# A change to a kernel

A Trainium2 kernel in raw Bass. Each change is traced through the code before it is run; then its result is given, and at the end why.

## The inputs

From the reference program:

~~~python
D_MODEL = 1024
BATCH = 1
SEQ = 128
DEPTH = 2
DEC_BATCH = 1
DEC_SEQ = 256
PAST_LEN = 128
GRID_W = 64
N_MIXERS = 2
N_HY = (DEPTH + 1) // 2
N_RG = DEPTH // 2
HY_ORDER = 2
HY_SHORT = 3
FILTER_BANDS = 16
FILTER_EMB = 1 + 2 * FILTER_BANDS
FILTER_HIDDEN = 64
FILTER_EPS = 1e-6
MIN_DECAY = math.log(1e-2) / 0.3
MAX_DECAY = math.log(1e-2) / 1.5
D_RNN = D_MODEL
RG_BLOCK = 256
RG_NBLOCKS = D_RNN // RG_BLOCK
RG_CONV = 4
RG_C = 8.0
N_EXPERTS = 16
N_GROUPS = 4
EXPERTS_PER_GROUP = N_EXPERTS // N_GROUPS
TOP_K = 2
D_EXPERT = 1024
MOE_BLOCK = 128
NORM_EPS = 1e-6
kernel_name = 'hybrid_hyena_rglru_moe_diffusion_step'
~~~

The reference program's inputs, by name, type and shape:

~~~text
x_prompt: float32 [1, 128, 1024]
x_sample: float32 [1, 256, 1024]
state_rglru: float32 [1, 1, 2, 1024]
c: float32 [1, 1024]
c_ctx: float32 [1024]
ada_w: float32 [2, 1024, 6144]
ada_b: float32 [2, 6144]
norm_mix: float32 [2, 1024]
norm_moe: float32 [2, 1024]
norm_final: float32 [1024]
hy_w_in: float32 [1, 1024, 3072]
hy_b_in: float32 [1, 3072]
hy_conv_w: float32 [1, 3, 3072]
hy_conv_b: float32 [1, 3072]
hy_f_w1: float32 [1, 33, 64]
hy_f_b1: float32 [1, 64]
hy_f_freq: float32 [1, 64]
hy_f_w2: float32 [1, 64, 64]
hy_f_b2: float32 [1, 64]
hy_f_w3: float32 [1, 64, 4096]
hy_f_skip: float32 [1, 2, 1024]
hy_w_out: float32 [1, 1024, 1024]
hy_b_out: float32 [1, 1024]
rg_w_in: float32 [1, 1024, 2048]
rg_b_in: float32 [1, 2048]
rg_conv_w: float32 [1, 4, 1024]
rg_conv_b: float32 [1, 1024]
rg_wa: float32 [1, 2, 4, 256, 256]
rg_ba: float32 [1, 2, 1024]
rg_wx: float32 [1, 2, 4, 256, 256]
rg_bx: float32 [1, 2, 1024]
rg_lambda: float32 [1, 2, 1024]
rg_w_out: float32 [1, 1024, 1024]
rg_b_out: float32 [1, 1024]
router_w: float32 [1024, 16]
router_bias: float32 [16]
moe_w1: float32 [2, 16, 1024, 1024]
moe_w3: float32 [2, 16, 1024, 1024]
moe_w2: float32 [2, 16, 1024, 1024]
~~~

## The kernel

This version passes the check below. Parts that the changes do not touch are left out, as marked.

~~~python
from contextlib import ExitStack
import collections
import math
import numpy as np
import concourse.bass as bass
from concourse import mybir
F32 = mybir.dt.float32
BF16 = mybir.dt.bfloat16
I32 = mybir.dt.int32
ALU = mybir.AluOpType
ACT = mybir.ActivationFunctionType
AX = mybir.AxisListType.X
P = 128
D = 1024
KD = D // P
CTX, LAT, GRID = 128, 256, 64
N = CTX + LAT
NT = N // P
# ... lines 19 to 29 left out
NX = (N - BASE) // EXTRA
# ... lines 31 to 177 left out
def program(nc, A, y_prompt, y_sample, new_state):
    where, (pool, pool_order, pool_count) = plan(), pool_plan()
    with ExitStack() as ctx:
# ... lines 181 to 183 left out
        def S(name):
            if name not in sems:
                sems[name] = ctx.enter_context(nc.semaphore(name))
            return sems[name]
        halves = sb("halves", [P, SLOTS * WORDS])
        ring = halves[:, 0:SLOTS * WORDS].rearrange("p (s w) -> p s w", s=SLOTS)
        xc = sb("xc", [P, KD, N])
        h = sb("h", [P, NT, D])
        acc = halves[:, ACC_AT:ACC_AT + NT * D]
        hT = sb("hT", [P, KD * N])
        misc = sb("misc", [P, KD * N])
# ... lines 195 to 204 left out
        pre = sb("pre", [P, 2, N])
        rw = sb("rw", [P, KD, 32])
        small = sb("small", [P, 100])
        PS = ctx.enter_context(nc.psum_tensor("PS", [P, 8, HALF], F32))
# ... lines 209 to 235 left out
        lags = halves[:, W_AT + 6656:W_AT + 6656 + 2 * N]
        zf = [halves[:, W_AT + 2048 * hh:W_AT + 2048 * hh + 4 * N].rearrange("p (b n) -> p b n", b=4) for hh in range(2)]
# ... lines 238 to 241 left out
        stack = sb("stack", [P, 2, N])
# ... lines 243 to 259 left out
        gpT = cut(hT, 1600, N)
# ... lines 261 to 263 left out
        streams = ((0, slice(0, CTX)), (1, slice(CTX, N)))
# ... lines 265 to 268 left out
        Xgpick = cut(misc, 1184, NT * P).rearrange("p (t r) -> p t r", t=NT)
        Xxg = cut(misc, 1568, 256)
        XxT = cut(misc, 1824, 256).rearrange("p (c m) -> p c m", m=P)
        XgpT = cut(misc, 2080, N)
# ... lines 273 to 379 left out
                    load_expert(4, 0, 0, ("o_mm", 16))
                    load_expert(5, 0, 0, ("o_mm", 16))
                    load_expert(1, 1, 1, ("o_mm", 16))
                    load_expert(2, 1, 1, ("o_mm", 16))
                sp.wait_ge(S("route"), before("route", l) + 1)
                load_first_two(0, 2)
                load_last(1, 1)
                with sp.Fori(1, NE // UNROLL - 1) as group:
                    for r in range(UNROLL):
                        e = group * UNROLL + r
                        load_first_two(1 - r, e + 1)
                        load_last(r, e)
                load_first_two(1, NE - 1)
                load_last(0, NE - 2)
                load_last(1, NE - 1)
        @block.scalar
        def _(act):
            a = nc.scalar
            act.dma_start(VT[:, :, :], A["vectors"]).then_inc(S("v_in"), 16)
            act.dma_start(cst[:, 0:NEARLY], A["cst"][:, 0:NEARLY]).then_inc(S("ones_in"), 16)
            act.dma_start(window, A["window"]).then_inc(S("win_in"), 16)
            act.dma_start(lags, A["lag"]).then_inc(S("lag_in"), 16)
            act.dma_start(cst[:, NEARLY:NKEPT], A["cst"][:, NEARLY:NKEPT]).then_inc(S("cst_in"), 16)
            act.dma_start(hyena_cst, A["cst"][:, NKEPT:NCOL]).then_inc(S("hyena_in"), 16)
            act.dma_start(rw[:, :, :], A["router_cols"]).then_inc(S("rw_in"), 16)
            act.wait_ge(S("v_in"), 16)
            a.activation(pre[:, 0, 0:16], cond, ACT.Sigmoid).then_inc(S("c_sig"), 1)
            def emptied(key, dst):
                u = pool[key][0]
                act.wait_ge(S("pl_mm"), u + 1)
                a.activation(dst, PS[:, 3 + u % 5, 0:dst.shape[1]], ACT.Copy).then_inc(S("pl_act"), 1)
            def argument(i, parts):
                act.wait_ge(S("f_mm"), i + 1)
                act.wait_ge(S("f_fb"), i + 1)
                a.activation(f_arg[0:parts, :], PS[0:parts, 1, 0:N], ACT.Identity, bias=f_bias[0:parts, :],
                             scale=fcols[0:parts, 1:2]).then_inc(S("f_arg"), 1)
            def sine(i, parts, dst):
                act.wait_ge(S("f_red"), i + 1)
                a.activation(dst, f_arg[0:parts, :], ACT.Sin).then_inc(S("f_sin"), 1)
            def squares(tag, ks, sem=None, value=0):
                for n, k in enumerate(ks):
                    if sem is not None:
                        act.wait_ge(S(sem), value + n)
                    a.activation(h_ch[:, k, :], xc[:, k, :], ACT.Square).then_inc(S("sq"), 1)
            argument(0, 64)
            sine(0, 64, f_h1)
            argument(1, P)
            sine(1, P, stack[:, 0, :])
            act.wait_ge(S("f_sin"), 2)
            a.activation(stack[0:64, 1, :], stack[0:64, 0, :], ACT.Copy)
            a.activation(stack[64:P, 1, :], stack[64:P, 0, :], ACT.Copy, scale=-1.0).then_inc(S("f_stack"), 1)
            def norm_root(tag):
                act.wait_ge(S("ss_mm"), tag + 1)
                a.activation(rs, PS[:, NORM_BANK[tag], 0:96], ACT.Sqrt, bias=eps, scale=1.0 / D).then_inc(S("rms"), 1)
            def modulate(tag):
                l = tag // 2
                sh = SH2 if tag % 2 else SH1
                act.wait_ge(S("modA"), tag + 1)
                for k in range(BY_ACT):
                    act.wait_ge(S("nrm"), before("nrm", tag) + k + 1)
                    for s, cs in streams:
                        ins = a.activation(hT3[:, k, cs], hT3[:, k, cs], ACT.Identity,
                                           bias=MOD[:, l, 8 * sh + k, s:s + 1], scale=MODA[:, tag, k, s:s + 1])
                    ins.then_inc(S("hT_act"), 1)
            def table(function):
                a.activation(small[:, 99:100], eps, function).then_inc(S("table"), 1)
            def norm(tag, sem, value):
                if tag:
                    table(ACT.Sqrt)
                squares(tag, NORM_ORDER[tag], sem, value)
                norm_root(tag)
                modulate(tag)
            def expert_layer(l):
                with act.Fori(0, NE // UNROLL) as group:
                    for r in range(UNROLL):
                        e = group * UNROLL + r
                        extra = act.value_load(counts_i[0:1, bass.ds(e, 1)], min_val=0, max_val=NX)
                        done = act.value_load(counts_i[0:1, NE:][0:1, bass.ds(e, 1)], min_val=0, max_val=2 * LAYERS * NX)
                        act.wait_ge(S("w1_mm"), before("w1_mm", l) + e + 1)
                        a.activation(hid, PS[:, 2, :], ACT.Sigmoid).then_inc(S("sig"), 1)
                        with act.If(extra > 0):
                            with act.Fori(0, extra) as j:
                                n = done + j
                                act.wait_ge(S("x_gpT_mm"), n + 1)
                                a.activation(XgpT, PS[:, 7, 0:N], ACT.Copy).then_inc(S("x_gpT"), 1)
                                act.wait_ge(S("x_xT_mm"), n + 1)
                                a.activation(XxT, PS[:, 1, 0:256].rearrange("p (c m) -> p c m", m=P), ACT.Copy) \
                                    .then_inc(S("x_xT"), 1)
                                act.wait_ge(S("x_w1_mm"), X_BEGUN + n + 1)
                                a.activation(Xhid, PS[:, 4, 0:256], ACT.Sigmoid).then_inc(S("x_sig"), 1)
                                act.wait_ge(S("x_hT_mm"), n + 1)
                                a.activation(XhidT, PS[:, 0, 0:256].rearrange("p (c m) -> p c m", m=P), ACT.Copy) \
                                    .then_inc(S("x_hT"), 1)
                        act.wait_ge(S("hidT_mm"), before("hidT_mm", l) + e + 1)
                        a.activation(hidT, PS[:, 2, :].rearrange("p (c m) -> p c m", m=P), ACT.Copy) \
                            .then_inc(S("hidT"), 1)
                        if r:
                            with act.If(group < NE // UNROLL - 1):
                                for i, bank in enumerate(TOKEN_BANKS):
                                    act.wait_ge(S("xT_mm"), before("xT_mm", l) + 2 * group + i + 3)
                                    a.activation(xT[:, i, :, :], PS[:, bank, :].rearrange("p (c m) -> p c m", m=P), ACT.Copy) \
                                        .then_inc(S("xT"), 1)
                        if r:
                            act.wait_ge(S("gpT_mm"), before("gpT_mm", l) + group + 1)
                            act.wait_ge(S("c_mm"), SPREAD + before("c_mm", l) + 8 * group)
                            a.activation(gpT, PS[:, 3, 0:N], ACT.Copy).then_inc(S("gpT"), 1)
            def spectrum(i):
                for ft in (0, 2):
                    for r in range(2):
                        emptied(("K", i, ft, r), spec[i][r][:, ft, :])
            def filter_abs(i):
                act.wait_ge(S("pl_dve"), pool["rows", i, NT - 1, 1][2])
                if i:
                    act.wait_ge(S("pl_mm"), pool["sums", i - 1][0] + 1)
                a.activation(fab, fb, ACT.Abs).then_inc(S("f_abs"), 1)
                a.activation(f_abs[i // 2], fa, ACT.Abs).then_inc(S("f_abs"), 1)
            def ada_rows(g):
                act.wait_ge(S("ada_mm"), 8 * g + 8)
                if g:
                    act.wait_ge(S("pl_mm"), pool["mod", g - 1][0] + 1)
                a.activation(RG, PS[:, 2, :], ACT.Copy).then_inc(S("rows_ev"), 1)
            def in_tile(ct):
                act.wait_ge(S("in_mm0"), ct + 1)
                if ct >= 2:
                    act.wait_ge(S("cv_done0"), ct - 1)
                a.activation(pre[:, ct % 2, :], PS[:, ct % 2, 0:N], ACT.Identity,
                             bias=VT[:, 0, HB + ct:HB + ct + 1]).then_inc(S("in_ev0"), 1)
                act.wait_ge(S("in_ev0"), ct + 1)
                dst = (acc_ch, h_ch, misc3)[ct // 8][:, ct % 8, :]
                a.activation(dst, pre[:, ct % 2, :], ACT.Identity, bias=VT[:, 0, HCB + ct:HCB + ct + 1],
                             scale=VT[:, 0, HW + 24 + ct:HW + 25 + ct]).then_inc(S("cv_mid0"), 1)
            def skip(i):
                n, hh = i // 2, i % 2
                act.wait_ge(S("pl_mm"), pool["z", i, NT - 1][0] + 1)
                for b in range(4):
                    ct = 4 * hh + b
                    a.activation(zf[hh][:, b, :], zf[hh][:, b, :], ACT.Copy,
                                 scale=half_skip[:, 8 * n + ct:8 * n + ct + 1]).then_inc(S("zs"), 1)
            def z_rows(i):
                for t in range(NT):
                    emptied(("z", i, t), z_tok[:, t, :])
            def mixer0():
                act.wait_ge(S("x_in"), 16)
                squares(0, NORM_ORDER[0])
                norm_root(0)
                filter_abs(0)
                spectrum(0)
                ada_rows(0)
                filter_abs(1)
                spectrum(1)
                modulate(0)
                for ct in range(24):
                    in_tile(ct)
                    if ct in (1, 3):
                        filter_abs(2 + ct // 2)
                        spectrum(2 + ct // 2)
                    if ct % 4 == 1 and 5 <= ct < 20:
                        z_rows(ct // 4 - 1)
                        skip(ct // 4 - 1)
                    if ct % 4 == 1 and ct >= 5:
                        ada_rows(ct // 4)
            def rec_tile(ct):
                act.wait_ge(S("in_mm1"), ct + 1)
                if ct >= 2:
                    act.wait_ge(S("cv_done1"), ct - 1)
                a.activation(pre[:, ct % 2, :], PS[:, ct % 2, 0:N], ACT.Identity,
                             bias=VT[:, 1, RB + 8 + ct:RB + 9 + ct]).then_inc(S("in_ev1"), 1)
                act.wait_ge(S("in_ev1"), ct + 1)
                a.activation(h_ch[:, ct, :], pre[:, ct % 2, :], ACT.Identity, bias=VT[:, 1, RCB + ct:RCB + ct + 1],
                             scale=VT[:, 1, RW + 8 + ct:RW + 9 + ct]).then_inc(S("cv_mid1"), 1)
            def gelu_tile(ct):
                act.wait_ge(S("in_mm1"), ct + 9)
                a.activation(acc_ch[:, ct, :], PS[:, ct % 2, 0:N], ACT.Identity, bias=VT[:, 1, RB + ct:RB + ct + 1]) \
# ... lines 553 to 564 left out
            def gate_tiles(j):
# ... lines 566 to 569 left out
                for m, dst in ((0, R), (1, I)):
                    for c in range(2):
# ... lines 572 to 574 left out
                        a.activation(dst[:, c, :], PS[:, 2 + u % 6, 0:N], ACT.Tanh, scale=0.5,
# ... lines 576 to 622 left out
            for l in range(LAYERS):
# ... lines 624 to 629 left out
                def token_tile(i):
                    act.wait_ge(S("tok_mm"), before("tok_mm", l) + i + 1)
                    a.activation(h[:, i // 2, i % 2 * HALF:i % 2 * HALF + HALF].rearrange("p (k c) -> p k c", k=4),
                                 PS[:, 2 + i, :].rearrange("p (c k) -> p k c", k=4), ACT.Copy).then_inc(S("tok"), 1)
                table(ACT.Exp)
                act.wait_ge(S("rt_mm"), before("rt_mm", l) + 1)
                a.activation(pre[:, 0, :], PS[:, 0, 0:N], ACT.Copy).then_inc(S("rt_ev"), 1)
# ... lines 637 to 641 left out
                for i, bank in enumerate(TOKEN_BANKS):
                    act.wait_ge(S("xT_mm"), before("xT_mm", l) + i + 1)
                    a.activation(xT[:, i, :, :], PS[:, bank, :].rearrange("p (c m) -> p c m", m=P), ACT.Copy) \
# ... lines 645 to 665 left out
        def _(pe):
            def mm(out, lhsT, rhs, start, stop):
                return nc.tensor.matmul(out, lhsT, rhs, start=start, stop=stop)
            def tr(out, in_):
                n = in_.shape[0]
                return nc.tensor.transpose(out, in_, ident[0:n, 0:n])
# ... lines 672 to 694 left out
            def mod_columns(g):
                bank = take(("mod", g))
                pe.wait_ge(S("rows_ev"), g + 1)
                for c in range(4):
                    last = tr(PS[:, bank, P * c:P * c + P], RG[:, P * c:P * c + P])
# ... lines 700 to 726 left out
            def z_rows(i):
                pe.wait_ge(S("fold"), i + 1)
                for t in range(NT):
                    bank = take(("z", i, t))
                    for b in range(4):
                        last = tr(PS[:, bank, P * b:P * b + P], zf[i % 2][:, b, P * t:P * t + P])
# ... lines 733 to 759 left out
            mm(PS[0:64, 1, 0:N], f_w1, features, True, True).then_inc(S("f_mm"), 1)
# ... lines 761 to 784 left out
            def in_tile(ct):
# ... lines 786 to 788 left out
                for k in range(KD):
                    last = mm(PS[:, ct % 2, 0:N], w[:, k, P * (ct % 2):P * (ct % 2) + P], hT3[:, k, :],
                              k == 0, k == KD - 1)
                last.then_inc(S("in_mm0"), 1)
            def out_half(half, dcs):
                for q in (2 * half, 2 * half + 1):
                    piece(("out", q))
                for dc in dcs:
                    for k in range(4 * half, 4 * half + 4):
                        w = piece(("out", k // 2)).rearrange("p (k n) -> p k n", k=2)
                        last = mm(PS[:, dc, 0:N], w[:, k % 2, P * dc:P * dc + P], acc_ch[:, k, :], k == 0, k == KD - 1)
                    if half:
                        last.then_inc(S("o_mm"), 1)
            def mixer0():
                pe.wait_ge(S("f_sin"), 1)
                mm(PS[:, 1, 0:N], f_w2, f_h1, True, True).then_inc(S("f_mm"), 1)
# ... lines 805 to 854 left out
            def mixer1():
                def in_tile1(i):
# ... lines 857 to 862 left out
                    for k in range(KD):
                        if i == 0:
                            channel_ready(2, k)
                        last = mm(PS[:, ct % 2, 0:N], w[:, k, P * (ct % 4):P * (ct % 4) + P], hT3[:, k, :],
                                  k == 0, k == KD - 1)
                    last.then_inc(S("in_mm1"), 1)
                def gates(j):
# ... lines 870 to 872 left out
                    for m, key in enumerate(("wa", "wx")):
# ... lines 874 to 876 left out
                        for c in range(2):
# ... lines 878 to 880 left out
                            for k in range(2):
                                last = mm(PS[:, 2 + u % 6, 0:N], w[:, 8 * d + 2 * n + k, P * c:P * c + P],
                                          h_ch[:, 2 * n + k, :], k == 0, k == 1)
                            last.then_inc(S("rg_mm"), 1)
                def out_tiles(dcs, ks):
                    for dc in dcs:
                        for k in ks:
                            w = wslot(("out", 1, k // 4)).rearrange("p (k n) -> p k n", k=4)
                            last = mm(PS[:, out_bank(1, dc), 0:N], w[:, k % 4, P * dc:P * dc + P], acc_ch[:, k, :],
                                      k == 0, k == KD - 1)
                        if k == KD - 1:
                            last.then_inc(S("o_mm"), 1)
                for i in range(4):
                    in_tile1(i)
                for j in range(8):
                    gates(j)
                    in_tile1(4 + j)
                for i in range(12, 16):
                    in_tile1(i)
                for q in range(2):
                    ready(("out", 1, q))
                pe.wait_ge(S("rg_sig"), 32)
                pe.wait_ge(S("y_mix"), 3)
                out_tiles(range(4), range(6))
                pe.wait_ge(S("in_ev1"), 16)
                pe.wait_ge(S("rec_out"), 1)
                tr(PS[0:16, 0, 0:P], state_cols).then_inc(S("st_mm"), 1)
                pe.wait_ge(S("y_mix"), 4)
                out_tiles(range(4), (6, 7))
                out_tiles((4, 5), range(KD))
                pe.wait_ge(S("st_ev"), 1)
                out_tiles((6, 7), range(KD))
            def token_tile(l, i):
                t, half = i // 2, i % 2
                for c in range(4):
                    last = tr(PS[:, 2 + i, P * c:P * c + P], hT3[:, 4 * half + c, P * t:P * t + P])
                last.then_inc(S("tok_mm"), 1)
            def router(l):
                pe.wait_ge(S("rw_in"), 16)
                for kk in range(2):
                    for j in range(4):
                        channel_ready(2 * l + 1, j + 4 * kk)
                        last = mm(PS[32 * j:32 * j + 32, 0, 0:N], rw[:, j + 4 * kk, :], hT3[:, j + 4 * kk, :],
                                  kk == 0, kk == 1)
                last.then_inc(S("rt_mm"), 1)
                token_tile(l, 0)
                pe.wait_ge(S("rt_ev"), before("rt_ev", l) + 1)
                for t in range(NT):
                    last = tr(PS[:, 1, P * t:P * t + P], pre[:, 0, P * t:P * t + P])
                last.then_inc(S("rt_mm"), 1)
                for i in range(1, 6):
                    token_tile(l, i)
                pe.wait_ge(S("rt_mask"), before("rt_mask", l) + 1)
                mask = e3(chosen[:, 0:3 * NE])
                mm(PS[:, 1, 0:4 * NE], earlier_rows, chosen, True, False)
                for u in range(NT):
                    out = PS[:, 1, NE * (u + 1):NE * (NT + 1)].rearrange("p (t e) -> p t e", e=NE)
                    last = mm(out, all_rows, mask[:, u:u + 1, :].broadcast_to([P, NT - u, NE]), False, u == NT - 1)
                last.then_inc(S("rt_mm"), 1)
                pe.wait_ge(S("tok"), before("tok", l + 1))
            def chunk(rows, c):
                return rows[:, 2 * P * (c // 2):2 * P * (c // 2) + 2 * P].rearrange("p (c j) -> p j c", j=2)[:, c % 2, :]
            def gather(l, bank, groups, picked, width):
                m = P // groups
                for t in range(NT):
                    for g in range(groups):
                        last = mm(PS[m * g:m * g + m, bank, 0:width], picked[:, t, :],
                                  h[:, t, width * g:width * g + width], t == 0, t == NT - 1)
                return last
            def tokens_of_two(i):
                for c in range(4):
                    at = HALF * i + P * c
                    for t in range(NT):
                        last = mm(PS[:, TOKEN_BANKS[i], P * c:P * c + P], h[:, t, at:at + P], pick[:, t, :],
                                  t == 0, t == NT - 1)
                last.then_inc(S("xT_mm"), 1)
            def weight(r, c):
                return ring[:, moe_slot(r, c), :].rearrange("p (k n) -> p k n", k=4)
            def expert_layer(l):
                def arrived(c, r, group):
                    slot = moe_slot(r, c)
                    use = where["moe", l, slot][1]
                    if c < 4:
                        pe.wait_ge(S(f"w_ready{slot}"), 16 * use + group * 16)
                    else:
                        pe.wait_ge(S(f"w_ready{slot}"), 16 * (use + r) + group * 32)
                def extra_pass(r, group, e, n):
                    m, width = EXTRA, 256
                    pe.wait_ge(S("x_pick"), n + e + (NE * l + 1))
# ... lines 970 to 978 stand in the diff
                    last.then_inc(S("x_xT_mm"), 1)
                    pe.wait_ge(S("x_xT"), n + 1)
                    for b, at, done_sem in ((4, 0, "x_w1_mm"), (5, 2, "x_w13_mm")):
                        for k in range(KD):
                            for g in range(4):
# ... lines 984 to 989 stand in the diff
                    last.then_inc(S("x_hT_mm"), 1)
                    pe.wait_ge(S("x_hT"), n + 1)
                    for k in range(KD):
                        arrived(4 + k // 4, r, group)
                        for g in range(4):
                            last = mm(PS[m * g:m * g + m, 6, 0:width], XhidT[:, k % 2, m * (k // 2):m * (k // 2) + m],
                                      weight(r, 4 + k // 4)[:, k % 4, width * g:width * g + width], k == 0, k == KD - 1)
                    last.then_inc(S("x_w2_mm"), 1)
                    pe.wait_ge(S("x_yo"), n + 1)
                    pe.wait_ge(S("x_gpT"), n + 1)
                    pe.wait_ge(S("hid"), before("hid", l) + e + 1)
                    for k, bank in X_COMBINE:
                        g, kk = k // 2, k % 2
                        mm(PS[:, bank, 0:N], Xyo[m * g:m * g + m, P * kk:P * kk + P], XgpT[m * g:m * g + m, :],
                           True, True).then_inc(S("x_c_mm"), 1)
                pe.wait_ge(S("pick"), before("pick", l) + UNROLL)
                for i in range(2):
                    tokens_of_two(i)
                pe.wait_ge(S("route"), before("route", l) + 1)
                m = BASE
                def combine(k, bank):
                    g, c = k // 4, k % 4
                    mm(PS[:, bank, 0:N], yo[g][:, P * c:P * c + P], gpT, True, True).then_inc(S("c_mm"), 1)
                def passed(passes_done, bank):
                    at = [b for k, b in X_COMBINE].index(bank)
                    pe.wait_ge(S("x_acc"), X_ADDED - 8 + 8 * passes_done + at + 1)
                def spread(l, pair, passes_done, lo, hi):
                    for i in range(lo, hi):
                        bank = SPREAD_BANKS[i]
                        if i == 0:
                            pe.wait_ge(S("acc_done"), added(l, pair))
                        if bank in SPREAD_BANKS[:i]:
                            pe.wait_ge(S("acc_done"), added(l, pair, SPREAD_BANKS.index(bank) + 1))
                        else:
                            passed(passes_done, bank)
                        combine(COMBINE[i][0], bank)
                with pe.Fori(0, NE // UNROLL) as group:
                    for r in range(UNROLL):
                        e = group * UNROLL + r
                        extra = pe.value_load(counts_i[0:1, bass.ds(e, 1)], min_val=0, max_val=NX)
                        done = pe.value_load(counts_i[0:1, NE:][0:1, bass.ds(e, 1)], min_val=0, max_val=2 * LAYERS * NX)
                        for b, at, done_sem in ((2, 0, "w1_mm"), (3, 2, "w13_mm")):
                            for k in range(KD):
                                half = k // 4
                                c = at + half
                                if k % 4 == 0:
                                    if b == 2 and r == 0:
                                        pe.wait_ge(S("xT"), before("xT", l) + 2 * group + half + 1)
                                    arrived(c, r, group)
                                for g in range(2):
                                    last = mm(PS[m * g:m * g + m, b, :], xT[:, half, k % 4, m * r:m * r + m],
                                              weight(r, c)[:, k % 4, HALF * g:HALF * g + HALF], k == 0, k == KD - 1)
                            last.then_inc(S(done_sem), 1)
                        pe.wait_ge(S("yo"), GATED + before("yo", l) + e)
                        with pe.If(extra > 0):
                            with pe.Fori(0, extra) as j:
                                extra_pass(r, group, e, done + j)
                        if r:
                            with pe.If(group < NE // UNROLL - 1):
                                pe.wait_ge(S("pick"), before("pick", l) + e + 3)
                                passed(done + extra, TOKEN_BANKS[0])
                                tokens_of_two(0)
                        else:
                            with pe.If(group > 0):
                                spread(l, group, done + extra, 0, 4)
                        pe.wait_ge(S("hid"), before("hid", l) + e + 1)
                        passed(done + extra, 2)
                        for c in range(4):
                            last = tr(PS[:, 2, P * c:P * c + P], chunk(hid, c))
                            if c == 0:
                                last.then_inc(S("w13_last"), 1)
                        last.then_inc(S("hidT_mm"), 1)
                        if r:
                            with pe.If(group < NE // UNROLL - 1):
                                passed(done + extra, TOKEN_BANKS[1])
                                tokens_of_two(1)
                            pe.wait_ge(S("gpick"), before("gpick", l) + e + 1)
                            passed(done + extra, 3)
                            for t in range(NT):
                                last = tr(PS[:, 3, P * t:P * t + P], gpick[:, t, :])
# ... lines 1070 to 1104 left out
            for i, (half, t) in enumerate(Y_ORDER):
                pe.wait_ge(S("acc_done"), added(LAYERS, 0) + 4 + 4 * half)
                bank = 2 + 2 * t + half
                for c in range(4):
                    last = tr(PS[:, bank, P * c:P * c + P], xc[:, 4 * half + c, P * t:P * t + P])
                last.then_inc(S("y_mm"), 1)
        @block.vector
        def _(dve):
# ... lines 1113 to 1171 left out
            def norm_apply(tag):
# ... lines 1173 to 1175 left out
                for k in range(KD):
                    v.tensor_tensor(hT3[:, k, :], xc[:, k, :], PS[:, 1, 0:N], ALU.mult).then_inc(S("nrm"), 1)
# ... lines 1178 to 1234 left out
            def fold(i):
# ... lines 1236 to 1240 left out
                for lo, hi in ((0, CTX), (CTX, N)):
# ... lines 1242 to 1259 left out
            def finish(i):
# ... lines 1261 to 1269 left out
                for lo, hi in ((0, CTX), (CTX, N)):
# ... lines 1271 to 1379 left out
            def recurrence(j):
# ... lines 1381 to 1391 left out
                for c in range(2):
                    col = ST + 8 * d + 2 * n + c
                    for s, lo, hi in ((0, 0, CTX), (1, CTX, N)):
# ... lines 1395 to 1461 left out
            def route(l):
# ... lines 1463 to 1469 left out
                parts = PS[:, 1, 0:N].rearrange("p (t j e) -> p t e j", t=NT, j=4)[:, :, 0:NE, :]
# ... lines 1471 to 1538 left out
            def expert_layer(l):
# ... lines 1540 to 1565 left out
                def extra_picks():
                    one_hot(Xpick, extra_iota, xcols[:, 0:3], None, EXTRA, "x_pickA")
                    one_hot(Xgpick, extra_iota, xcols[:, 0:3], xcols[:, 3:6], EXTRA, "x_pick")
                def extra_pass(group, r, e, n):
# ... lines 1570 to 1572 left out
                    dve.wait_ge(S("x_sig"), n + 1)
                    xch.link(v.tensor_tensor(Xhid, Xhid, PS[:, 4, 0:256], ALU.mult))
                    dve.wait_ge(S("x_w13_mm"), X_BEGUN + n + 1)
                    v.tensor_tensor(Xhid, Xhid, PS[:, 5, 0:256], ALU.mult).then_inc(S("x_hid"), 1)
                    dve.wait_ge(S("x_pick"), n + e + (NE * l + 1))
                    dve.wait_ge(S("x_gpT_mm"), n + 1)
                    xch.link(v.tensor_scalar(xcols[:, 0:3], xcols[:, 0:3], -float(EXTRA), None, ALU.add))
                    extra_picks()
                    dve.wait_ge(S("x_w2_mm"), n + 1)
                    v.tensor_copy(Xyo, PS[:, 6, 0:256]).then_inc(S("x_yo"), 1)
                    dve.wait_ge(S("acc_done"), added(l, group, 8 * r))
                    dve.wait_ge(S("x_acc"), X_ADDED + 8 * n)
                    for i, (k, bank) in enumerate(X_COMBINE):
                        dve.wait_ge(S("x_c_mm"), 8 * n + i + 1)
                        add_expert(l, k, bank).then_inc(S("x_acc"), 1)
                    assert xch.n == DVE_EXTRA_LINKS
                take(cols[:, 0:3], rankm, 0)
                take(cols[:, 3:6], gates, 0)
                link(take(pcols, rankm, 1))
                for r, column in enumerate((cols[:, 0:3], pcols)):
                    one_hot(pick[:, :, BASE * r:BASE * r + BASE], base_iota, column, None, BASE, "pick")
                count_extras(l)
                with dve.Fori(0, NE // UNROLL) as group:
                    for r in range(UNROLL):
                        e = group * UNROLL + r
                        ch = Chain(dve, S("moe_chain"), DVE_BASE_LINKS * (e + NE * l))
                        extra = dve.value_load(counts_i[0:1, bass.ds(e, 1)], min_val=0, max_val=NX)
                        done = dve.value_load(counts_i[0:1, NE:][0:1, bass.ds(e, 1)], min_val=0, max_val=2 * LAYERS * NX)
                        take(xcols[:, 0:3], rankm, e)
                        take(xcols[:, 3:6], gates, e)
                        take(cols[:, 0:3], rankm, e)
                        take(cols[:, 3:6], gates, e)
                        ch.link(take(pcols, rankm, e + 2))
                        ch.link(v.tensor_scalar(xcols[:, 0:3], xcols[:, 0:3], -float(BASE), None, ALU.add))
                        extra_picks()
                        dve.wait_ge(S("xT_mm"), before("xT_mm", l) + 2 * group + 2)
                        one_hot(pick[:, :, BASE * r:BASE * r + BASE], base_iota, pcols, None, BASE, "pick")
                        dve.wait_ge(S("sig"), before("sig", l) + e + 1)
                        ch.link(v.tensor_tensor(hid, hid, PS[:, 2, :], ALU.mult))
                        one_hot(gpick[:, :, BASE * r:BASE * r + BASE], base_iota, cols[:, 0:3], cols[:, 3:6], BASE,
                                "gpick")
                        dve.wait_ge(S("w13_mm"), before("w13_mm", l) + e + 1)
                        v.tensor_tensor(hid, hid, PS[:, 3, :], ALU.mult).then_inc(S("hid"), 1)
                        with dve.If(extra > 0):
                            with dve.Fori(0, extra) as j:
                                extra_pass(group, r, e, done + j)
                        if not r:
                            with dve.If(group > 0):
                                add_output(l, group, [(k, bank) for (k, _), bank in zip(COMBINE, SPREAD_BANKS)], done + extra)
                        dve.wait_ge(S("x_pick"), done + extra + e + (NE * l + 1))
                        dve.wait_ge(S("gpick"), before("gpick", l) + e + 1)
                        dve.wait_ge(S("w2_mm"), before("w2_mm", l) + e + 1)
                        dve.wait_ge(S("c_mm"), SPREAD + before("c_mm", l) + 8 * group)
                        for g in range(2):
                            last = v.tensor_copy(yo[g][BASE * r:BASE * r + BASE, :], PS[BASE * g:BASE * g + BASE, 6, :])
                        last.then_inc(S("yo"), 1)
                        assert ch.n == DVE_BASE_LINKS, ch.n
                add_output(l, NE // UNROLL, last_tiles(l))
            for l in range(LAYERS):
                if l == 0:
                    mixer0()
                else:
                    norm(2 * l)
                    mixer1()
                residual(l)
                norm(2 * l + 1)
                route(l)
                expert_layer(l)
            dve.wait_ge(S("y_sq"), 6)
            two = sumsq.rearrange("p (t h) -> p t h", h=2)
            link(v.tensor_tensor(rstd, two[:, :, 0], two[:, :, 1], ALU.add))
            v.tensor_scalar(rstd, rstd, 1.0 / D, EPS, ALU.mult, ALU.add).then_inc(S("y_var"), 1)
            dve.wait_ge(S("y_rms"), 1)
            link(v.reciprocal(rstd, rstd))
            dve.wait_ge(S("nf_in"), 16)
            for t in range(NT):
                v.scalar_tensor_tensor(h[:, t, :], PS[:, 2 + 2 * t:4 + 2 * t, :].rearrange("p b n -> p (b n)"),
                                       rstd[:, t:t + 1], nf, ALU.mult, ALU.mult).then_inc(S("y_out"), 1)
Z_ORDER = ((0, 0), (0, 1), (1, 0), (2, 0), (1, 1), (2, 1))
COMBINE = ((0, 2), (4, 3), (1, 4), (5, 5), (2, 7), (6, 0), (3, 6), (7, 1))
# ... lines 1653 to 1659 stand in the diff
def laid_out(inputs, features):
    vectors = np.zeros((4, P, P), np.float32)
    def put(block, at, a):
        rows = np.asarray(a, np.float32).reshape(-1, P)
        vectors[block, at:at + rows.shape[0]] = rows
    for block, at, name in ((0, HB, "hy_b_in"), (0, HW, "hy_conv_w"), (0, HCB, "hy_conv_b"), (1, SKIP, "hy_f_skip"),
                            (1, RB, "rg_b_in"), (1, RW, "rg_conv_w"), (1, RCB, "rg_conv_b"), (1, LAM, "rg_lambda"),
                            (2, BA, "rg_ba"), (2, BX, "rg_bx"), (2, ST, "state_rglru"), (2, NMIX, "norm_mix"),
                            (2, NMOE, "norm_moe"), (3, ADAB, "ada_b"), (3, BO, "hy_b_out"), (3, BO + 8, "rg_b_out"),
                            (1, COND, "c_ctx"), (1, COND + 8, "c")):
        put(block, at, inputs[name])
    for i, name in enumerate(("hy_f_b1", "hy_f_freq", "hy_f_b2")):
        vectors[0, FCOL + i] = np.tile(np.asarray(inputs[name]).reshape(-1), 2)
    vectors[2, RBIAS:RBIAS + NE] = np.asarray(inputs["router_bias"]).reshape(NE, 1)
    x = np.concatenate([np.asarray(inputs["x_prompt"])[0], np.asarray(inputs["x_sample"])[0]], 0)
    router = np.zeros((P, KD, 32), np.float32)
    router[:, :, 0:NE] = np.asarray(inputs["router_w"]).reshape(KD, P, NE).transpose(1, 0, 2)
    filter_in = np.zeros((64, 576), np.float32)
    filter_in[0:33, 0:N] = features
    filter_in[0:33, N:N + 64] = np.asarray(inputs["hy_f_w1"])[0]
    filter_in[:, N + 64:N + 192] = np.tile(np.asarray(inputs["hy_f_w2"])[0], (1, 2))
    return np.ascontiguousarray(vectors.transpose(2, 0, 1)), \
        np.ascontiguousarray(x.T.reshape(KD, P, N).transpose(1, 0, 2)), router, filter_in
def kernel(**inputs):
    import concourse.bacc as bacc
    from concourse.bass_utils import run_bass_kernel_spmd
    nc = bacc.Bacc("TRN2", target_bir_lowering=False, num_devices=1, dynamic_dma_scratch_size=1024)
    arrays = {name: np.ascontiguousarray(inputs[name]) for name in _INS}
    arrays["cst"], features, arrays["window"], arrays["lag"] = constants()
    arrays["vectors"], arrays["x"], arrays["router_cols"], arrays["filter_in"] = laid_out(inputs, features)
    A = {name: nc.dram_tensor(f"in_{name}", a.shape, F32, kind="ExternalInput").ap() for name, a in arrays.items()}
    outs = [nc.dram_tensor(f"out_{i}", shape, F32, kind="ExternalOutput").ap() for i, shape in enumerate(_OUTS)]
    program(nc, A, *outs)
    r = run_bass_kernel_spmd(nc, [{f"in_{n}": a for n, a in arrays.items()}], core_ids=[0])
    return tuple(r.results[0][f"out_{i}"] for i in range(len(_OUTS)))
~~~

## The check

Each version is built for the chip and then run in the instruction-level simulator with its race detector on. The run must end, and the outputs must be finite and agree with the reference within bounds. A version can fail by a data race, a semaphore race, a deadlock, NaN or inf, wrong values, a read of memory that it has not written, or a refusal by the build. The simulator fills memory that was never written with NaN and refuses most reads of bytes that still belong to an earlier tile. The race detector takes semaphore waits and drains, with what follows from them, as order. Queue order serves between TensorE's matmuls and transposes, except in the row-tile case below; on another engine it does not order a compute instruction's write after an earlier compute instruction's read, whatever the distance. It also counts as data races, when nothing orders them, two engines on one PSUM bank and 32-partition quadrant, reads included; two matmuls from different row tiles of one tiling mode into one bank and quadrant; and two Pool instructions in which different Q7 cores both read or both write the same 16 partitions, the cores being counted from each operand's start partition. A wait on an engine's compute instruction covers its earlier compute instructions. Most reads of SBUF or PSUM bytes last written under another tensor's name are refused, padding included.

## Change 1, to the kernel above

~~~diff
--- before.py
+++ after.py
@@ -970,9 +970,6 @@
                     pe.wait_ge(S("acc_done"), added(l, group, 8 * r))
                     pe.wait_ge(S("x_acc"), X_ADDED + 8 * n)
                     gather(l, 0, 4, Xpick, width).then_inc(S("x_G_mm"), 1)
-                    for t in range(NT):
-                        last = tr(PS[:, 7, P * t:P * t + P], Xgpick[:, t, :])
-                    last.then_inc(S("x_gpT_mm"), 1)
                     pe.wait_ge(S("x_xg"), n + 1)
                     for c in range(2):
                         last = tr(PS[:, 1, P * c:P * c + P], Xxg[:, P * c:P * c + P])
@@ -984,6 +981,9 @@
                                 last = mm(PS[m * g:m * g + m, b, 0:width], XxT[:, k % 2, m * (k // 2):m * (k // 2) + m],
                                           weight(r, at + k // 4)[:, k % 4, width * g:width * g + width], k == 0, k == KD - 1)
                         last.then_inc(S(done_sem), 1)
+                    for t in range(NT):
+                        last = tr(PS[:, 7, P * t:P * t + P], Xgpick[:, t, :])
+                    last.then_inc(S("x_gpT_mm"), 1)
                     pe.wait_ge(S("x_hid"), n + 1)
                     for c in range(2):
                         last = tr(PS[:, 0, P * c:P * c + P], chunk(Xhid, c))
@@ -1653,7 +1653,7 @@
 Y_ORDER = ((0, 0), (0, 1), (0, 2), (1, 0), (1, 1), (1, 2))
 SPREAD_BANKS = (6, 4, 5, 7, 1, 0, 3, 4)
 TOKEN_BANKS = (0, 5)
-X_COMBINE = ((0, 6), (2, 4), (4, 0), (6, 5), (1, 7), (3, 1), (5, 2), (7, 3))
+X_COMBINE = ((0, 0), (2, 2), (4, 6), (6, 4), (1, 5), (3, 7), (5, 3), (7, 1))
 _INS = ["ada_w", "norm_final", "hy_w_in", "hy_f_w3", "hy_w_out", "rg_w_in", "rg_wa", "rg_wx", "rg_w_out", "moe_w1",
         "moe_w3", "moe_w2"]
 _OUTS = [(1, CTX, D), (1, LAT, D), (1, 1, 2, D)]
~~~

### Trace

1. The diff, hunk by hunk.
 - Hunk 1 removes from PE's `extra_pass` the three transposes of `Xgpick` into PSUM bank 7 and their `x_gpT_mm` increment, which stood between the `x_G_mm` gather and the `x_xg` wait.
 - Hunk 2 puts the same lines after the two matmul groups (banks 4 and 5, `x_w1_mm` and `x_w13_mm`) and before `pe.wait_ge(S("x_hid"), n + 1)`.
 - Hunk 3 permutes the banks of `X_COMBINE` from 6,4,0,5,7,1,2,3 to 0,2,6,4,5,7,3,1. The k order stays 0,2,4,6,1,3,5,7.

2. PE's new order in a pass with index n: gather into bank 0 and `x_G_mm`; wait `x_xg` >= n+1; transposes into bank 1 and `x_xT_mm`; `pe.wait_ge(S("x_xT"), n + 1)`; w1 into bank 4; w13 into bank 5; transposes into bank 7 and `x_gpT_mm`; wait `x_hid`; and so on. The increment of `x_gpT_mm` now lies behind the wait on `x_xT`.

3. Who raises `x_xT`? The Activation engine, in its own `extra_pass` loop: `act.wait_ge(S("x_gpT_mm"), n + 1)`, then the copy of bank 7 into `XgpT`, then `act.wait_ge(S("x_xT_mm"), n + 1)`, then the copy into `XxT` with `.then_inc(S("x_xT"), 1)`. No hunk touches this block. The `x_gpT_mm` wait comes first in program order, and waits on one engine's stream are passed in turn.

4. First pass by hand, n = 0. PE issues the gather (`x_G_mm`) and, once `x_xg` is 1, the bank 1 transposes, so `x_xT_mm` becomes 1. It then waits for `x_xT` >= 1. The Activation engine is at `x_gpT_mm` >= 1, value 0, and cannot reach the copy that raises `x_xT`. PE cannot reach the transposes that raise `x_gpT_mm`. Each waits for the other.

5. Could another increment open it? `x_gpT_mm` is raised only in the moved lines as far as the print shows; `gpT_mm` is a different semaphore for the base pass. `x_xT` has its one printed increment in the Activation loop. The thresholds n+1 follow `done + j`, a running count, so an earlier pass leaves the value at exactly n. A middle pass would stand the same way, and no slack exists. Could PE's 64-deep queue pull the transposes ahead? The Trainium skill's TensorE page limits the pull-ahead to LDWEIGHTS; matmuls stay in program order. The cycle stays.

6. Is the pass ever run? It is under `pe.If(extra > 0)`. `gather` gives each extra pass EXTRA rows of 32 (m = P // 4, with `m, width = EXTRA, 256`), and two experts of BASE rows share 128 columns, so BASE is 64. There are 384 tokens with top 2 of 16 experts: 768 assignments, 48 on average. Exceeding 64 needs one expert a third above the mean in either of two layers, which ordinary uneven routing gives readily. The inputs' counts are not printed, so this is very likely rather than proved. If no expert exceeded 64, the moved lines would never execute.

7. Hunk 3, its operands. Bank 6 takes its combine after `x_yo`, which follows the DVE read of `PS[:, 6, 0:256]`. Bank 0 is read into `XhidT` before `x_hT`, waited on; banks 4 and 5 are read by DVE and Activation before `x_hid`, waited on; bank 7 before `x_gpT`, waited on; bank 1 before `x_xT`; banks 2 and 3 before `hid`, waited on. Neighbouring combines come from different row tiles, but all eight banks are distinct. DVE uses the same tuple, so k and bank agree on both sides.

8. The release of the banks: `passed` looks up `.index(bank)`, so its thresholds follow the new order. Bank 2 is now second, so `passed(done + extra, 2)` waits for fewer adds than before. In an r = 0 trip of group 0, does the next expert's w13 write bank 3 before DVE has added combine (5, 3)? Bank 3's own wait, `passed(done + extra, 3)`, is printed only under `if r`; the lines after it, 1070 to 1104, are left out. Left open as a possible race, and it can only arise after an extra pass has finished.

9. Weighing. The circular wait between PE (`x_xT`, with `x_gpT_mm` behind it) and the Activation engine (`x_gpT_mm`, with `x_xT` behind it) holds on every schedule once a first extra pass runs. It stops that pass before any permuted combine is issued, so step 8's question is not reached. The run is expected to hang at the first expert with more than 64 tokens; the only escape is routing that never overflows.

Verdict before the run: it deadlocks (chance of passing: 3 in 100).

### Result

The version deadlocked.

~~~text
DeadlockException: Deadlock detected!
simulate(): machine quiescent with 43 timeline(s) still parked — deadlock:
  core 0 I-1064: parked on SemWait { wait: SyncWait { sync_type: semaphore, id: 177, ant_name: Some("x_gpT_mm"), wait_mode: sem_ge_reg, wait_value: None, wait_reg: Some("Activation_tmp_1061") }, receive_overhead_ns: 8 }
  core 0 I-220: parked on SemWait { wait: SyncWait { sync_type: semaphore, id: 129, ant_name: Some("x_w1_mm"), wait_mode: sem_ge_reg, wait_value: None, wait_reg: Some("SP_tmp_217") }, receive_overhead_ns: 0 }
  core 0 I-3031: parked on SemWait { wait: SyncWait { sync_type: semaphore, id: 180, ant_name: Some("x_xT"), wait_mode: sem_ge_reg, wait_value: None, wait_reg: Some("PE_tmp_3025") }, receive_overhead_ns: 29 }
[cut]
~~~

## Trying a fix

Step 4 found this: the Activation engine is parked on `x_gpT_mm` and PE on `x_xT`; the printed message adds SP's wait on `x_w1_mm`, which starves behind PE. The moved transposes set it off. Activation must serve bank 1 first; moving its bank 7 copy keeps PE's new order.

~~~diff
--- before.py
+++ after.py
@@ -461,6 +461,4 @@
                             with act.Fori(0, extra) as j:
                                 n = done + j
-                                act.wait_ge(S("x_gpT_mm"), n + 1)
-                                a.activation(XgpT, PS[:, 7, 0:N], ACT.Copy).then_inc(S("x_gpT"), 1)
                                 act.wait_ge(S("x_xT_mm"), n + 1)
                                 a.activation(XxT, PS[:, 1, 0:256].rearrange("p (c m) -> p c m", m=P), ACT.Copy) \
@@ -468,4 +466,6 @@
                                 act.wait_ge(S("x_w1_mm"), X_BEGUN + n + 1)
                                 a.activation(Xhid, PS[:, 4, 0:256], ACT.Sigmoid).then_inc(S("x_sig"), 1)
+                                act.wait_ge(S("x_gpT_mm"), n + 1)
+                                a.activation(XgpT, PS[:, 7, 0:N], ACT.Copy).then_inc(S("x_gpT"), 1)
                                 act.wait_ge(S("x_hT_mm"), n + 1)
                                 a.activation(XhidT, PS[:, 0, 0:256].rearrange("p (c m) -> p c m", m=P), ACT.Copy) \
~~~

Activation now serves `x_xT`, `x_sig`, `x_gpT`, `x_hT` in PE's order, so the cycle is gone. PE still waits for `x_gpT` before combining, and earlier combines precede the transposes that permit overwriting `XgpT`. Counts stay the same. The remaining risk is the permuted `X_COMBINE`: `passed(done + extra, 2)` covers two adds instead of seven, and left-out lines may have relied on it for bank 6 or 3. A pass is more likely than not. Chance of passing: 77 in 100.

The patched version passed the check.

The run confirms that the cycle is gone and that the checker accepts the permuted `X_COMBINE` with it; that hunk was not tested alone, and the patched version was not run on a chip. The patch cures the fault and gives up the `XgpT` copy ahead of the `XxT` copy. "Activation must serve bank 1 first" holds only while PE's new order stays. The forecast's doubt over bank 6 guessed at left-out lines. Its doubt over bank 3 was wrong: the seven adds of the old wait stopped short of bank 3, whose add came eighth, so no line could have relied on that wait for it.

## Why change 1 failed

Two engines deadlock when each waits for an increment that stands behind the other's wait. Before the change PE raised `x_gpT_mm` ahead of its wait on `x_xT`, so the Activation loop could take bank 7 first.

The deciding order is in the code. A chip would hang too (not run): the Trainium skill's page on debugging hangs names an unsatisfiable set of semaphore waits as a cause.

The trace in hindsight. The trace's forecast was right, and steps 3 and 4 decided it. Step 3 has one false name: "in its own `extra_pass` loop". The printed Activation loop is inline, under `with act.Fori(0, extra) as j:`; the semaphore order it quotes is right.

Step 6 inferred BASE as 64 and rested on a guess that some expert overflows. The parked waits settle that an extra pass was entered.

Step 8 rested on left-out lines. Its doubt about bank 3 was not reached in the failing run. The patched version keeps the permuted `X_COMBINE` and passed, so the checker found no race there; this settles nothing about the chip.

To carry over. When a block with a semaphore increment moves behind another wait on its engine, walk the consumer engine's stream in program order and check that the increment which that other wait needs does not stand, directly or through further engines, behind a wait that only the moved increment can satisfy.
